# A change to a kernel

A Trainium2 kernel in raw Bass. Each change is traced through the code before it is run; then its result is given, and at the end why.

## The inputs

From the reference program:

~~~python
D_MODEL = 1024
BATCH = 1
SEQ = 512
DEPTH = 2
DEC_BATCH = 8
DEC_SEQ = 8
PAST_LEN = 1024
PAGE_SIZE = 128
N_AB = (DEPTH + 1) // 2
N_C = DEPTH // 2
HA = 4
DVA = D_MODEL // (2 * HA)
DQA = DVA // 2
HB = 4
DKB = D_MODEL // (2 * HB)
DVB = DKB
HC = 8
KVC = 2
DHC = D_MODEL // HC
HI = 8
DI = 64
HX = 4
DHX = D_MODEL // HX
N_MEM = 256
D_FF = 256 * ((8 * D_MODEL // 3 + 255) // 256)
CONV_W = 3
ROPE_THETA = 500000.0
ROT_DIV = 4
Q_BLOCK = 128
HGRN_CHUNK = 64
DSA_TOPK_MAX = 256
EPS = 1e-6
AB_SPLITS = (2 * HA * DQA, 2 * HA * DQA, HA * DVA, HB * DKB, HB * DKB, HB * DVB, HB * DVB)
C_SPLITS = (HC * DHC, KVC * DHC, KVC * DHC, HI * DI, DI, HI)
AB_WIDTH = sum(AB_SPLITS)
C_WIDTH = sum(C_SPLITS)
kernel_name = 'hybrid_diffattn_hgrn2_dsa_decode_step'
~~~

The reference program's inputs, by name, type and shape:

~~~text
x_prompt: float32 [1, 512, 1024]
x_sample: float32 [8, 8, 1024]
cache_diff_k: float32 [1, 80, 128, 4, 128]
cache_diff_v: float32 [1, 80, 128, 4, 128]
state_hgrn: float32 [1, 8, 4, 128, 128]
cache_dsa_k: float32 [1, 80, 128, 2, 128]
cache_dsa_v: float32 [1, 80, 128, 2, 128]
cache_dsa_ik: float32 [1, 80, 128, 64]
cache_mem_k: float32 [2, 8, 256, 4, 256]
cache_mem_v: float32 [2, 8, 256, 4, 256]
state_ffn_conv: float32 [2, 8, 2, 2816]
page_table: int32 [8, 8]
mem_prompt: float32 [1, 256, 1024]
norm_mix: float32 [2, 1024]
w_in_ab: float32 [1, 1024, 3584]
diff_lq1: float32 [1, 64]
diff_lk1: float32 [1, 64]
diff_lq2: float32 [1, 64]
diff_lk2: float32 [1, 64]
diff_subln: float32 [1, 128]
hgrn_lb_logits: float32 [2, 512]
hgrn_onorm: float32 [1, 128]
w_out_ab: float32 [1, 1024, 1024]
w_in_c: float32 [1, 1024, 2120]
idx_k_norm: float32 [1, 64]
w_out_c: float32 [1, 1024, 1024]
norm_x: float32 [2, 1024]
norm_mem: float32 [2, 1024]
w_xq: float32 [2, 1024, 1024]
w_xk: float32 [2, 1024, 1024]
w_xv: float32 [2, 1024, 1024]
w_xo: float32 [2, 1024, 1024]
norm_ffn: float32 [2, 1024]
w_ffn_in: float32 [2, 1024, 5632]
conv_ffn_w: float32 [2, 3, 2816]
conv_ffn_b: float32 [2, 2816]
w_ffn_out: float32 [2, 2816, 1024]
norm_final: float32 [1024]
~~~

## The kernel

This version passes the check below. Parts that the changes do not touch are left out, as marked.

~~~python
import math
import numpy as np
import concourse.bass as bass
from concourse import mybir
from contextlib import ExitStack
D = 1024
SEQ = 512
NB, TS = 8, 8
NSAMP = NB * TS
TOK = SEQ + NSAMP
NTILE = 5
PAST, PAGE = 1024, 128
NPAGE = PAST // PAGE
DEPTH = 2
H = 4
DFF = 2816
KC = D // 128
# ... lines 18 to 34 left out
def constants():
    c = np.zeros((128, NCONST), np.float32)
    def put(name, a):
        at, n = CONST[name]
# ... lines 39 to 43 left out
    off = np.arange(120)[None, :] - 56
# ... lines 45 to 79 left out
class Turns:
    def __init__(self, *banks):
        self.who, self.at = [], []
# ... lines 83 to 85 left out
    def add(self, w):
        self.who.append(w)
        self.at.append(self.banks[self.turn % len(self.banks)] if self.banks else None)
        self.turn += 1
        return len(self.who) - 1
    def before(self, n):
        return max((m for m in range(n) if self.at[m] == self.at[n]), default=None)
    def align(self, n, rest=0):
        while len(self.who) % n != rest:
            self.who.append(None)
# ... lines 96 to 111 left out
def build(nc, A, O):
    f32, bf16, u8, i32, f32r = (mybir.dt.float32, mybir.dt.bfloat16, mybir.dt.uint8, mybir.dt.int32, mybir.dt.float32r)
    ALU, ACT, AX = mybir.AluOpType, mybir.ActivationFunctionType, mybir.AxisListType
    NW, NV, NC_ = 5, 3, 3
    NBANK = 6
# ... lines 117 to 119 left out
    with ctx:
        ctx.enter_context(nc.allow_non_contiguous_dma(reason="narrow rows of small operands"))
        def sb(name, shape, dt=f32):
            return ctx.enter_context(nc.sbuf_tensor(name, shape, dt))
# ... lines 124 to 130 left out
        xT = sb("xT", [128, KC, TOK])
        rs = sb("rs", [128, TOK])
        def two(name, shape):
            with nc.sbuf_tensor(name, shape, f32) as plain:
                pass
            return plain, sb(name + "_r", shape, f32r)
        hT, hH = two("hT", [128, KC, TOK])
        xr, xL = two("xr", [128, KC, TOK])
# ... lines 139 to 145 stand in the diff
        small = sb("small", [128, 10])
        misc = sb("misc", [128, 64])
        stat = sb("stat", [128, 80])
        pt = sb("pt", [1, 64], i32)
        gs_t = sb("gs_t", [128, 80])
        edec_t = sb("edec_t", [128, 32])
# ... lines 152 to 170 left out
        def bank(n):
            return PS[:, (n % NBANK) * 512:(n % NBANK) * 512 + 512]
        FAT = 224
        FPIECES = ((0, 0, 288, FAT, True), (0, 288, TOK, 512, True), (1, 0, 224, 800, False), (1, 224, TOK, 1024, True))
        def fset(n):
            assert n % 3 == 0
            return PS[:, (n % NBANK) * 512:(n % NBANK) * 512 + 1536]
# ... lines 178 to 190 left out
        oflat = oT[:, :, :].rearrange("p c t -> p (c t)")
        hflat = hT[:, :, :].rearrange("p c t -> p (c t)")
        xflat = xr[:, :, :].rearrange("p c t -> p (c t)")
        def chunks(*parts):
            at = [(v, c) for v in parts for c in range(v.shape[1])]
            return lambda k: at[k][0][:, at[k][1], :]
        hX = chunks(hH[:, :, :]), chunks(xL[:, :, :])
        def plain(v):
            return v.bitcast(f32)
# ... lines 200 to 217 left out
        L = {
# ... lines 219 to 248 left out
            "c_tm": region(3328, 5, 1280), "v_c": region(9728, 5, 256), "kT_c": xflat[:, 0:2 * TOK].rearrange("p (c t) -> p c t", c=2), "qT_c": hT[:, :, :],
# ... lines 250 to 252 left out
            "yT": xr[:, :, :], "y": [hflat[:, D * i:D * i + D] for i in range(4)] + [oflat[:, 3072:3072 + D]],
        }
        def own_rows(g):
            return L["qzx"][:, :, 128 * g:128 * g + 160].rearrange("p c (b w) -> p c b w", w=40)[:, :, :, 0:8]
# ... lines 257 to 266 stand in the diff
        def mem_high(u):
# ... lines 268 to 280 stand in the diff
        NORMS = {"ab_out": (2, 4608, 5760), "xo0": (6, 7936, 9088), "down01": (1, 5760, 12672),
                 "c_out": (3, 5120, 6272), "xo1": (7, 7936, 9088), "down11": (8, 5760, 12672)}
        NORM_AT = {name: n for n, name in enumerate(NORMS)}
        C_PLACES = [C[:, i, :] for i in range(NC_)] + [spare[:, 0:2048], xflat[:, 0:2048], xflat[:, 2048:4096]]
        FIRST = 16 * 9
        ROWS = {"mem0": 16, "hgrn": 144, "ffn0": 192, "ikn": 224, "mem1": 224, "ffn1": 272}
        RULED = [(4, 0)] + [(i, 256 + 512 * i) for i in range(4)]
        JOBS_AP = [(i, h) for pair in ((0, 3), (1, 2)) for h in range(H) for i in pair]
# ... lines 289 to 301 left out
        w_free = sem("w_free")
        c_full = [sem(f"c_full{i}") for i in range(NP)]
        c_pool = [sem(f"c_pool{i}") for i in range(NC_)]
        c_free = sem("c_free")
        proj_done = sem("proj_done")
        proj_act = sem("proj_act")
        proj_dve = sem("proj_dve")
# ... lines 309 to 325 left out
        stores = sem("stores")
        kv_in = sem("kv_in")
        swapped = sem("swapped")
        v_moved = sem("v_moved")
# ... lines 330 to 336 stand in the diff
                                       "p_scores", "p_max", "p_exp", "p_probs", "p_out", "p_copied", "q_rot", "k_rot", "qz_built",
                                       "cq_rot", "ck_rot", "sel_ready", "qs_ready",
                                       "ik_mean", "ik_root", "ikd_ready", "ik_rot", "iq_rot", "iqd_ready", "srelu_used", "x_half", "x_half_copied")}
        stored = {}
        def halves(w, cols, nk=KC):
            v = w.rearrange("(k p) n -> p k n", p=128)
            ks = 4 if sum(z - a for a, z in cols) <= 256 else 2
            return [(v, k, min(ks, nk - k), cols) for k in range(0, nk, ks)]
        def slot_view(t, ring, n):
            _, _, nk, cols = stream[n]
            width = sum(z - a for a, z in cols)
            return t[:, n % ring, 0:nk * width].rearrange("p (k c) -> p k c", c=width)
        blk = lambda a, b, step=512: [[(i, min(i + step, b))] for i in range(a, b, step)]
        HALF = ((0, FH), (FH, FC))
        ORDER = {}
        stream = []
        def add(name, w, blocks, nk=KC):
            ORDER[name] = [halves(w, cols, nk) for cols in blocks]
            for b in ORDER[name]:
                stream.extend(b)
        def add_memory(l):
            add(f"xk{l}", A["w_xk"][l], blk(0, D))
            add(f"xv{l}", A["w_xv"][l], blk(0, D))
        add("a_in", A["w_in_ab"][0], blk(0, 1536))
# ... lines 361 to 367 stand in the diff
            for part, (a, z) in enumerate(HALF):
                add(f"up{l}{part}", A["w_ffn_in"][l], [[(128 * j, 128 * j + 128), (DFF + 128 * j, DFF + 128 * j + 128)]
                                                       for j in range(a, z)])
                add(f"down{l}{part}", A["w_ffn_out"][l][a * 128:z * 128, :], blk(0, D, 256), z - a)
        add_rest(0)
        iq, ik = ([b for b in halves(A["w_in_c"][0], [cols])] for cols in ((WC_IQ, WC_IK), (WC_IK, WC_END)))
        ORDER["c_idx"] = [iq[0:2] + ik + iq[2:4]]
        stream.extend(ORDER["c_idx"][0])
# ... lines 376 to 382 left out
        CL = []
# ... lines 384 to 403 left out
        LOADS, at = [], 0
# ... lines 405 to 410 left out
        def caches(slots, *args):
            nonlocal at
            first = len(CL)
# ... lines 414 to 417 left out
            LOADS.extend(run[:NC_] + early + run[NC_:])
        def rest(name, *names):
            nonlocal at
            at -= NW
            mark = len(LOADS)
            weights(name, *names)
            del LOADS[mark:mark + NW]
        def ffn(l):
# ... lines 426 to 432 stand in the diff
        rest("c_qkv", "xk1", "xv1")
        caches(dsa_slots)
        rest("c_out", "xq1")
        caches(cross_slots, 1)
        rest("xo1", *ffn(1))
        first_slot = {}
        for name, groups in ORDER.items():
# ... lines 440 to 451 left out
        def load_cache(eng, n, part):
            kind, b, first = CL[n]
# ... lines 454 to 456 left out
            slot = C_PLACES[at]
            if kind[0] == "m":
                src = A["cache_mem_" + kind[1]][int(kind[2]), b].rearrange("(m p) h d -> p m (h d)", p=128)
                eng.dma_start(slot.rearrange("p (m d) -> p m d", m=2), src).then_inc(c_full[at], 16)
# ... lines 461 to 470 left out
        def _(sp):
            def load_weights(n):
                v, k0, nk, cols = stream[n]
                if n >= NW:
                    sp.wait_ge(w_free, n - NW + 1)
                at = 0
                for a, b in cols:
                    sp.dma_start(slot_view(W, NW, n)[:, :, at:at + b - a], v[:, k0:k0 + nk, a:b]).then_inc(w_full[n % NW], 16)
                    at += b - a
            def small_operands():
                sp.dma_start(cst[:, 128:NCONST], A["consts"][:, 128:NCONST]).then_inc(first_in, 16)
                sp.dma_start(L["srow"][0:1, :], A["diff_subln"]).then_inc(first_in, 16)
                sp.dma_start(L["srow"][1:2, :], A["hgrn_onorm"]).then_inc(first_in, 16)
                sp.dma_start(L["srow"][2:10, :], A["hgrn_lb_logits"].rearrange("l (h k) -> (l h) k", h=H)).then_inc(first_in, 16)
                sp.dma_start(L["lev_in"], A["levels"]).then_inc(first_in, 16)
                for i, name in enumerate(("diff_lq1", "diff_lk1", "diff_lq2", "diff_lk2")):
                    sp.dma_start(L["lrow"][:, i, :], A[name].to_broadcast([128, 64])).then_inc(first_in, 16)
            sp.dma_start(cst[:, 0:128], A["consts"][:, 0:128]).then_inc(ident_in, 16)
            sp.dma_start(L["grow"][0:2, :], A["norm_mix"]).then_inc(mix_in, 16)
            for r, name in ((2, "norm_x"), (4, "norm_mem"), (6, "norm_ffn")):
                sp.dma_start(L["grow"][r:r + 2, :], A[name]).then_inc(gains_in, 16)
            for r in (8, 9):
                sp.dma_start(L["grow"][r:r + 1, :], A["norm_final"].unsqueeze(0)).then_inc(gains_in, 16)
            sp.dma_start(pt[0:1, :], A["page_table"].rearrange("b n -> (b n)").unsqueeze(0)).then_inc(pages_in, 16)
            for kind, n in LOADS:
                if kind == "w":
                    if n == 1:
                        sp.wait_ge(x_in[3], 16)
                    load_weights(n)
                    if n == NW - 1:
                        small_operands()
# ... lines 502 to 512 stand in the diff
            if n in POOL_SLOTS:
# ... lines 514 to 517 left out
        def _(pool):
            def rests(a, z):
                for n in range(a, z):
                    pool.wait_ge(hi_done, n + 1)
                    nc.gpsimd.tensor_tensor(slot_view(WL, NW, n), slot_view(W, NW, n), plain(slot_view(WH, NV, n)),
                                            ALU.subtract).then_inc(lo_pool, 1)
# ... lines 524 to 592 left out
        def _(pe):
# ... lines 594 to 601 left out
            def open_bank(who):
                n = pj.add(who)
                last = pj.last_use(n, NBANK)
                if last is not None:
                    w = pj.who[last]
                    pe.wait_ge(proj_act if w == "A" else proj_dve, pj.count(w, last + 1))
                return n
            def open_tr(who):
                n = tj.add(who)
                last = tj.before(n)
                if last is not None:
                    w = tj.who[last]
                    pe.wait_ge(tr_act if w == "A" else tr_dve, tj.count(w, last + 1))
# ... lines 615 to 627 left out
            def slots_of(b):
                for s, (_, k0, nk, _) in enumerate(b):
                    n = S["w"]
                    S["w"] += 1
                    split_ready(pe, n)
                    yield slot_view(WH, NV, n), slot_view(WL, NW, n), k0, nk, s == 0, s == len(b) - 1
            def project(name, src, tiles, who, ready=None, between=None):
                xh, xl = src
                for at, b in enumerate(ORDER[name]):
                    units = []
                    for wh, wl, k0, nk, first, last in slots_of(b):
# ... lines 639 to 641 left out
                        for u, (c0, rows) in enumerate(tiles):
# ... lines 643 to 645 left out
                            for k in range(nk):
                                if ready and at == 0:
                                    ready(u, k0 + k)
                                for e, (v, w) in enumerate(((xh, wh), (xh, wl), (xl, wh))):
                                    ins = mm(o, v(k0 + k)[:, c0:c0 + rows], w[:, k, :], start=first and k == 0 and e == 0,
                                             stop=last and k == nk - 1 and e == 2)
                            if last:
                                ins.then_inc(proj_done, 1)
                        if last:
# ... lines 655 to 682 stand in the diff
                pe.wait_ge(sq_added, 3 * NORM_AT[name] + 3)
                acc = two_chunks(NORMS[name][2])
# ... lines 685 to 757 left out
            def ap_scores(j, s):
                i, h = jobs[j]
                n = (i + 1) * 128
                for m in range(2):
                    r = slice(64 * m, 64 * m + 64)
                    mm(s[:, 512 * m:512 * m + n], qT[r, h, i * 128:i * 128 + 128], kT[r, h, 0:n], start=True, stop=False,
                       skip_group_check=True)
                for m in range(2):
                    ins = mm(s[:, 512 * m + n - 128:512 * m + n], identb[:, :], causalb[:, :], start=False, stop=True,
                             skip_group_check=True)
# ... lines 768 to 773 left out
            def as_scores(b, s):
# ... lines 775 to 781 left out
                for h in range(H):
                    ins = mm(s[32 * h:32 * h + 32, 1024:1088], qz[:, b, h, :], kT[:, h, SEQ:TOK], start=False, stop=True,
                             skip_group_check=True)
# ... lines 785 to 789 left out
            def as_values(b, s):
# ... lines 791 to 798 left out
                for h in range(H):
                    o = slice(32 * h, 32 * h + 32)
                    ins = mm(s[o, 0:128], PT[0:64, 8, o], a_v[0:64, 4, h * 128:h * 128 + 128], start=False, stop=True,
                             skip_group_check=True)
# ... lines 803 to 846 left out
            for b in range(NB):
# ... lines 848 to 852 left out
                own = sample_probs(b)
# ... lines 854 to 859 left out
                two = prompt_probs(2 * b + 1)
# ... lines 861 to 882 left out
            HQ, HK, EQ, ATT, KD, SS, ib = L["HQ"], L["HK"], L["B"], L["ATT"], L["KD"], L["SS"], L["ib"]
            def memory_slots():
                xh, xl = memX[0]
                for name in ("xk0", "xv0"):
                    for b in ORDER[name]:
                        banks = []
                        for wh, wl, k0, nk, first, last in slots_of(b):
# ... lines 890 to 898 left out
                            pe.drain().then_inc(w_free, 1)
                            yield
            memory = memory_slots()
            for n, h in enumerate(LEVELS):
                pe.wait_ge(handoff["qk_ready"], n + 1)
                for i, (c0, rows) in enumerate(COLS):
# ... lines 905 to 907 left out
                    if h >= 32:
# ... lines 909 to 913 left out
                        ins.then_inc(proj_done, 1)
# ... lines 915 to 919 left out
                    ins.then_inc(proj_done, 1)
                pe.drain().then_inc(handoff["qk_used"], 1)
# ... lines 922 to 927 left out
            t = open_tr("A")
# ... lines 929 to 949 stand in the diff
                         skip_group_check=True)
            ins.then_inc(proj_done, 1)
            def tile_out(i):
                u = open_bank("D")
                if i > 0:
                    pe.wait_ge(proj_dve, pj.count("D", held[i - 1] + 1))
                for e in range(H):
                    o = bank(u)[:, e * 128:e * 128 + 128]
                    ins = mm(o, ib[:, i, e * 128:e * 128 + 128], ATT[:, i, e, :], start=True, stop=i == 0)
                    if i > 0:
                        ins = mm(o, SS[:, i - 1, e, :], EQ[:, e, i * 128:i * 128 + 128], start=False, stop=True)
                ins.then_inc(proj_done, 1)
            def new_states(a):
                pe.wait_ge(handoff["vz_ready"], a + 1)
                for c in range(2):
                    u = [open_bank("D") for _ in range(2)]
                    for e in range(2):
                        r = slice(64 * e, 64 * e + 64)
                        mm(bank(u[e])[:, 0:512], L["KDs"][r, a, :], L["Vz"][r, a, 512 * c:512 * c + 512],
                           start=True, stop=True).then_inc(proj_done, 1)
            def head_means(k):
                rows = COLS[RULED[k][0]][1]
                pe.wait_ge(handoff["sq_done"], k + 1)
                t = open_tr("A")
                for e in range(H):
                    ins = mm(t[0:rows, 2 * e:2 * e + 2], L["sq"][:, k % 2, e * rows:(e + 1) * rows], const("ones")[:, 0:2],
                             start=True, stop=True)
                ins.then_inc(tr_done, 1)
            def head_spread(k):
                rows = COLS[RULED[k][0]][1]
# ... lines 980 to 988 stand in the diff
            new_states(1)
            tile_out(2)
            head_means(2)
            head_spread(1)
# ... lines 993 to 1007 stand in the diff
                        mean_over_features(before)
# ... lines 1009 to 1011 left out
                project_features(f"xq{l}", hX, "D", normed(before), memory)
                pe.drain().then_inc(handoff["cross_open"], 1)
# ... lines 1014 to 1038 left out
                def xs_keys():
# ... lines 1040 to 1044 left out
                    pe.drain().then_inc(c_free, 1)
# ... lines 1046 to 1146 left out
            ready = normed("down01")
# ... lines 1148 to 1153 left out
            def project_index():
                xh, xl = hX
# ... lines 1156 to 1270 left out
            def cp_scores(j):
# ... lines 1272 to 1275 left out
                for e in range(2):
                    h = 2 * hp + e
                    mm(PROMPT[:, 512 * e:512 * e + n], qT[:, h, i * 128:i * 128 + 128], kT[:, h // 4, 0:n], start=True, stop=False,
                       skip_group_check=True)
# ... lines 1280 to 1305 left out
            def cs_scores(p):
# ... lines 1307 to 1312 left out
                for part in ((0, 1), (2,)):
# ... lines 1314 to 1316 left out
                    for c in part:
                        e, a, z = bias[c]
                        r = slice(64 * e, 64 * e + 64)
                        mm(s[:, 512 * e + a:512 * e + z], L["expb"][r, p * 128:p * 128 + 128], L["sels"][r, a:z], start=True, stop=False,
                           skip_group_check=True)
# ... lines 1322 to 1333 left out
            def cs_values(bb):
# ... lines 1335 to 1339 left out
                for g, r in enumerate(rows):
                    ins = mm(out_bank(0)[r, :], PT[0:64, 8, r], v_tm[0:64, 4, g * 128:g * 128 + 128], start=False, stop=True,
                             skip_group_check=True)
# ... lines 1343 to 1356 left out
            for p in range(NB // 2):
# ... lines 1358 to 1366 left out
                own = cs_probs(p)
# ... lines 1368 to 1379 left out
                two = cp_probs(a + 1)
# ... lines 1381 to 1393 left out
                last = cp_probs(a + 3)
# ... lines 1395 to 1404 left out
        def _(act):
# ... lines 1406 to 1410 left out
            def ahead(k):
                while S["split"] < min(k, len(stream)):
                    n = S["split"]
                    S["split"] += 1
                    act.wait_ge(w_full[n % NW], w_target(n))
                    if n >= NV:
                        act.wait_ge(w_free, n - NV + 1)
                    fn(slot_view(WH, NV, n), slot_view(W, NW, n), ACT.Copy).then_inc(hi_done, 1)
# ... lines 1419 to 1493 left out
            def memory_rows(l):
                act.wait_ge(rows_in, ROWS[f"mem{l}"])
                squares_of(MEM_ROWS[l], COLS[0:2], MEM_JUNK[l], mem_ss, handoff["mem_sq"])
                first = len(tj.who)
# ... lines 1498 to 1633 left out
            fn(dsq, oT[:, 0:4, :], ACT.Square).then_inc(handoff["diff_sq"], 1)
# ... lines 1635 to 1644 left out
            act.wait_ge(handoff["f_ready"], 1)
            fn(L["QK"], L["B"], ACT.Ln).then_inc(handoff["logf"], 1)
            ahead(S["slot"] + 4)
            act.wait_ge(handoff["decay_d"], 1)
# ... lines 1649 to 1654 stand in the diff
            def keys_and_values(j):
                name, b = "kkvv"[j], j % 2
                if j == 0:
                    act.wait_ge(handoff["mem_rstd"], 1)
                if j == 2:
                    act.wait_ge(stores, 16 * S["stores"])
                for i in range(2):
                    fn(KV_OUT[0][:, i, 512 * b:512 * b + 512], tr("A"), ACT.Copy, scale=mem_rs[:, i:i + 1]).then_inc(tr_act, 1)
# ... lines 1663 to 1665 left out
            for n, h in enumerate(LEVELS):
# ... lines 1667 to 1672 left out
                ahead(min(first + 2 * n + 3, first + 16))
# ... lines 1674 to 1677 left out
            fn(L["B"], L["B"], ACT.Exp).then_inc(handoff["decay_e"], 1)
            keys_and_values(3)
# ... lines 1680 to 1693 stand in the diff
            def head_squares(k):
                n = pj.add("D")
                act.wait_ge(proj_done, pj.uses(n + 1))
                w = 4 * COLS[RULED[k][0]][1]
                fn(L["sq"][:, k % 2, 0:w], bank(n)[:, 0:w], ACT.Square).then_inc(handoff["sq_done"], 1)
            def head_roots(k):
                rows = COLS[RULED[k][0]][1]
                fn(L["osd"][0:rows, k, :], tr("A")[0:rows, 0:8:2], ACT.Sqrt, bias=eps_col[0:rows]).then_inc(tr_act, 1)
            def high(k):
                i, at = RULED[k]
                c0, rows = COLS[i]
                tr("D")
# ... lines 1706 to 1715 stand in the diff
            passed(4)
            head_squares(3)
            head_roots(2)
            high(1)
# ... lines 1720 to 1728 stand in the diff
                pj.align(3)
                for g, _ in enumerate(blocks(f"xq{l}")):
# ... lines 1731 to 1829 left out
            first = S["slot"]
# ... lines 1831 to 1993 left out
        def _(dve):
# ... lines 1995 to 1999 left out
            def ahead(k):
                while S["split"] < min(k, len(stream)):
                    n = S["split"]
                    S["split"] += 1
                    if n in POOL_SLOTS:
                        continue
                    dve.wait_ge(hi_done, n + 1)
                    v_.tensor_tensor(slot_view(WL, NW, n), slot_view(W, NW, n), plain(slot_view(WH, NV, n)), ALU.subtract).then_inc(lo_done, 1)
# ... lines 2008 to 2051 left out
            def pair():
                first = [pj.add("D") for _ in range(3)][0]
                dve.wait_ge(proj_done, pj.uses(first + 3))
                return fchunks(first)
# ... lines 2056 to 2068 left out
                    v_.tensor_tensor(mem_piece(memR[l], u), tr("D").rearrange("p (c t) -> p c t", c=4), gain, ALU.mult)\
# ... lines 2070 to 2078 left out
            def residual(name, after=None):
                pj.align(3)
                for b, _ in enumerate(blocks(name)):
                    both = xT[:, 2 * b:2 * b + 2, :]
# ... lines 2083 to 2276 left out
            HQ, HK, QK, B, ATT, SS = (L[k] for k in ("HQ", "HK", "QK", "B", "ATT", "SS"))
# ... lines 2278 to 2309 left out
            def attend_level(n, h):
                mask = levels[:, n, :]
                if n > 0:
                    dve.wait_ge(proj_dve, pj.count("D", len(pj.who)))
                for i, (c0, rows) in enumerate(COLS):
                    if i == 4 and h > 4:
                        continue
                    for v in banks("D", 1):
                        if h >= 32:
# ... lines 2319 to 2322 left out
                            ins.then_inc(proj_dve, 1)
                            continue
                        m = mask[0:rows, 0:rows].unsqueeze(1).to_broadcast([rows, H, rows])
                        v_.copy_predicated(ATT[0:rows, i, :, 0:rows], m,
                                           v[0:rows].rearrange("p (h t) -> p h t", h=H)[:, :, 0:rows]).then_inc(proj_dve, 1)
# ... lines 2328 to 2331 left out
            def decays(n):
# ... lines 2333 to 2339 left out
                v_.tensor_tensor(q[:, :, :, 0:h], anchor, cut(B)[:, :, :, 0:h], ALU.subtract).then_inc(handoff["decay_d"], 1)
# ... lines 2341 to 2346 left out
                v_.tensor_tensor(q[:, :, :, 0:h], q[:, :, :, 0:h], cut(HK)[:, :, :, 0:h], ALU.mult)\
                    .then_inc(handoff["qk_ready"], 1)
            decays(1)
            product(1)
            pass_by("b_values", 5)
            dve.wait_ge(proj_done, pj.uses(len(pj.who)))
            decays(2)
            attend_level(0, LEVELS[0])
            for n in range(2, len(LEVELS)):
                if n + 1 < len(LEVELS):
# ... lines 2357 to 2362 stand in the diff
                cut = lambda t: t[:, :, a:a + w * n].rearrange("p e (n s) -> p e n s", s=w)
                ins = v_.tensor_tensor(cut(KS), cut(B)[:, :, :, w - 1:w].to_broadcast([128, H, n, w]), cut(B), ALU.subtract)
# ... lines 2365 to 2374 left out
            dve.drain().then_inc(handoff["att_ready"], 1)
            for _ in range(8 + 5):
# ... lines 2377 to 2382 stand in the diff
                    if i == 0:
                        ins = v_.tensor_copy(SS[:, 0], new)
                    else:
                        dec = L["ends"][:, :, i:i + 1].to_broadcast([128, H, 128])
                        step(v_.tensor_tensor(SS[:, i], SS[:, i - 1], dec, ALU.mult))
                        ins = v_.tensor_tensor(SS[:, i], SS[:, i], new, ALU.add)
# ... lines 2389 to 2396 stand in the diff
                rows = COLS[i][1]
                return L["OB"][:, at:at + 4 * rows].rearrange("p (h t) -> p h t", h=H), slice(COLS[i][0], COLS[i][0] + rows), rows
            def gated(k):
                o, t, rows = by_head(k)
                dve.wait_ge(handoff["sq_done"], k + 1)
                for v in banks("D", 1):
                    v_.scalar_tensor_tensor(out=o, in0=v[:, 0:4 * rows].rearrange("p (h t) -> p h t", h=H), scalar=small[:, 1:2],
                                            in1=oT[:, 4:8, t], op0=ALU.mult, op1=ALU.mult).then_inc(proj_dve, 1)
            def rooted(k):
                rows = COLS[RULED[k][0]][1]
                tr("A")
                dve.wait_ge(tr_act, tj.count("A", len(tj.who)))
                r = L["ors"][0:rows, k, :]
                step(v_.reciprocal(r, L["osd"][0:rows, k, :]))
                v_.scalar_tensor_tensor(out=L["od"][0:rows, k % 2, 0:4 * rows].rearrange("p (h t) -> p h t", h=H),
                                        in0=ident[0:rows, 0:rows].unsqueeze(1).to_broadcast([rows, H, rows]), scalar=128.0,
                                        in1=r.unsqueeze(2).to_broadcast([rows, H, rows]), op0=ALU.mult, op1=ALU.mult)\
                    .then_inc(handoff["od_ready"], 1)
# ... lines 2415 to 2418 left out
            def o_rest(k):
                o, t, rows = by_head(k)
                dve.wait_ge(handoff["o_hi"], k + 1)
                v_.tensor_tensor(oL_ab[1][:, :, t], o, plain(oH[:, 4:8, t]), ALU.subtract).then_inc(handoff["onorm_done"], 1)
            def new_states(a):
                for c in range(2):
                    for e in range(2):
                        dve.wait_ge(handoff["s_dec"], 2 * a + e + 1)
                        for v in banks("D", 1):
# ... lines 2428 to 2436 stand in the diff
            new_states(1)
            gated(3)
            rooted(2)
            o_rest(0)
            ruled(1)
            gated(4)
# ... lines 2443 to 2454 stand in the diff
                pj.align(3)
                for g, _ in enumerate(blocks(f"xq{l}")):
                    if g == 0:
                        rstd_over_features()
                    v_.tensor_tensor(L["qxT"][:, 2 * g:2 * g + 2], pair(), over_features(), ALU.mult).then_inc(proj_dve, 3)
                    for _ in range(4 if g == 1 else 0):
                        tr("A")
                dve.drain().then_inc(handoff["q_ready"], 1)
# ... lines 2463 to 2548 left out
                for part, (first_chunk, _) in enumerate(HALF):
                    pj.align(3)
                    for j, _ in enumerate(blocks(f"up{l}{part}")):
                        both = pair()
# ... lines 2553 to 2599 left out
            first = S["slot"]
# ... lines 2601 to 2612 left out
                v_.tensor_tensor(mem_piece(memR[1], u), tr("D").rearrange("p (c t) -> p c t", c=4), gain, ALU.mult)\
# ... lines 2614 to 2699 left out
            def select(isc, out, rows, n, k):
                work, top, eq, rank = L["work"][0:rows, 0:n], L["top"][0:rows, :], L["eq"][0:rows, 0:n], L["rank"][0:rows, 0:n]
                c = L["cnt"][0:rows, :]
                src = isc
                for it in range(k // 8):
                    step(v_.max(out=top, in_=src))
                    if it < k // 8 - 1:
                        step(v_.match_replace(out=work, in_to_replace=top, in_values=src, imm_value=-3e38))
                        src = work
# ... lines 2709 to 2726 left out
            def largest(a, z):
                for it in range(a, z):
                    top, src = L["tops"][:, 8 * it:8 * it + 8], work if it else isc
# ... lines 2730 to 2754 left out
            mine, other, both, eq, rank = (L[name] for name in ("tops", "tops_other", "pairs", "eq", "rank"))
# ... lines 2756 to 2891 left out
    arrays, A, O = {}, {}, {}
# ... lines 2893 to 2895 left out
        A[name] = nc.dram_tensor(f"in_{name}", a.shape, mybir.dt.from_np(a.dtype), kind="ExternalInput").ap()
    for name, a in zip(("consts", "levels"), constants()):
        arrays[f"in_{name}"] = a
        A[name] = nc.dram_tensor(f"in_{name}", a.shape, mybir.dt.from_np(a.dtype), kind="ExternalInput").ap()
# ... lines 2900 to 2911 left out
~~~

## The check

Each version is built for the chip and then run in the instruction-level simulator with its race detector on. The run must end, and the outputs must be finite and agree with the reference within bounds. A version can fail by a data race, a semaphore race, a deadlock, NaN or inf, wrong values, a read of memory that it has not written, or a refusal by the build. The simulator fills memory that was never written with NaN and refuses most reads of bytes that still belong to an earlier tile.

## Change 1, to the kernel above

~~~diff
--- before.py
+++ after.py
@@ -139,7 +139,7 @@
         oT, oH = two("oT", [128, KC, TOK])
         W, WL = two("W", [128, NW, 1024])
         WH = sb("WH", [128, NV, 1024], f32r)
-        C = sb("C", [128, NC_, 2048])
+        C, C_r = two("C", [128, NC_, 2048])
         arena, arena_r = two("arena", [128, AW])
         spare, spare_r = two("spare", [128, 3072])
         gains = sb("gains", [128, 8, 10])
@@ -257,10 +257,9 @@
         aH, aL = (arena_r[:, at:at + FH * TOK].rearrange("p (c t) -> p c t", t=TOK) for at in (0, FH * TOK))
         def by_chunk(v, n):
             return v.rearrange("p (c t) -> p c t", c=n)
-        MEM_AT = (15360, 11008)
         memH = by_chunk(spare_r[:, 0:2048], 8)
-        memL, memR = ([(by_chunk(v[:, 2048:3072], 4), by_chunk(w[:, at:at + 1024], 4)) for at in MEM_AT]
-                      for v, w in ((spare_r, arena_r), (spare, arena)))
+        memL, memR = ([(by_chunk(v[:, 2048:3072], 4), by_chunk(w, 4)) for w in (c[:, 0, 0:1024], a[:, 11008:12032])]
+                      for v, c, a in ((spare_r, C_r, arena_r), (spare, C, arena)))
         memX = [(chunks(memH), chunks(*lo)) for lo in memL]
         def mem_piece(t, u):
             return t[u % 2][:, :, u // 2 * 128:u // 2 * 128 + 128]
@@ -268,13 +267,14 @@
             return memH[:, 4 * (u % 2):4 * (u % 2) + 4, u // 2 * 128:u // 2 * 128 + 128]
         MEM_ROWS = region(4608, 2, 1024), region(7336, 2, 1024)
         MEM_JUNK = region(6656, 1024), region(5288, 1024)
-        KV_OUT = [v.rearrange("p (m d) -> p m d", m=2) for v in (xflat[:, 2560:4608], oflat[:, 0:2048])]
-        KV_AT = {(0, "k"): KV_OUT[0], (0, "v"): KV_OUT[0], (1, "k"): KV_OUT[1], (1, "v"): KV_OUT[0]}
+        KV_OUT = [v.rearrange("p (m d) -> p m d", m=2) for v in (C[:, 2, :], oflat[:, 0:2048], xflat[:, 2560:4608])]
+        KV_AT = {(0, "k"): KV_OUT[0], (0, "v"): KV_OUT[0], (1, "k"): KV_OUT[1], (1, "v"): KV_OUT[2]}
         aX = chunks(aH), chunks(aL)
         def low(at, n):
             return arena_r[:, at:at + n * TOK].rearrange("p (c t) -> p c t", t=TOK)
         oL_ab, oL_x, oL_c = (low(14336, 4), low(6912, 4)), low(3328, KC), (low(7424, 4), low(14048, 4))
-        oX_ab, oX_x = (chunks(oH[:, :, :]), chunks(*oL_ab)), (chunks(oH[:, :, :]), chunks(oL_x))
+        oX_diff, oX_ab = (chunks(xL[:, 4:8, :]), chunks(oL_ab[0])), (chunks(oH[:, 4:8, :]), chunks(oL_ab[1]))
+        oX_x = chunks(oH[:, :, :]), chunks(oL_x)
         oX_c = chunks(oH[:, :, :]), chunks(*oL_c)
         def two_chunks(at):
             return region(at, 2, TOK)
@@ -330,7 +330,7 @@
         state_out = sem("state_out")
         handoff = {k: sem(k) for k in ("lam_in", "lam_e", "decay_d", "decay_e", "qk_ready", "qk_used", "f_ready", "logf",
                                        "relu_done", "relu_used", "isc_done", "silu_done", "prod_done", "act_hi", "rest_done", "h_hi", "o_raw", "o_hi",
-                                       "sq_done", "od_ready", "onorm_done", "gate_done", "wz_ready", "diff_sq", "diff_hi", "diff_lo", "diff_done",
+                                       "sq_done", "od_ready", "onorm_done", "gate_done", "wz_ready", "diff_sq", "diff_hi", "diff_lo", "kv_stored",
                                        "gates", "kd_ready", "eq_ready", "v_ready", "vz_ready", "s0_used", "s_dec", "att_ready", "states",
                                        "mem_sq", "mem_mean", "mem_root", "mem_rstd", "isc_out", "lists", "q_ready", "qz_ready", "cross_open",
                                        "s_scores", "s_max", "s_exp", "s_probs", "s_out", "s_copied",
@@ -361,7 +361,8 @@
         add("b_gates", A["w_in_ab"][0], blk(1536, 2560, 256) + blk(3072, 3584, 256))
         add("b_values", A["w_in_ab"][0], blk(2560, 3072))
         add_memory(0)
-        add("ab_out", A["w_out_ab"][0], blk(0, D, 256))
+        add("ab_diff", A["w_out_ab"][0][0:512, :], blk(0, D, 256), 4)
+        add("ab_out", A["w_out_ab"][0][512:1024, :], blk(0, D, 256), 4)
         def add_rest(l):
             add(f"xq{l}", A["w_xq"][l], blk(0, D, 256))
             add(f"xo{l}", A["w_xo"][l], blk(0, D, 256))
@@ -426,7 +427,7 @@
             return [f"up{l}0", f"down{l}0", f"up{l}1", f"down{l}1"]
         weights("a_in")
         caches(diff_slots)
-        rest("b_gates", "b_values", "xk0", "xv0", "ab_out", "xq0")
+        rest("b_gates", "b_values", "xk0", "xv0", "ab_diff", "ab_out", "xq0")
         caches(cross_slots, 0)
         rest("xo0", *ffn(0), "c_idx")
         caches(lambda: CL.extend([("ik", p, 0) for p in range(NB // 2)]))
@@ -502,11 +503,13 @@
                     continue
                 if n == 0:
                     sp.wait_ge(pages_in, 16)
+                if CL[n] == ("mk0", 0, 0):
+                    sp.wait_ge(handoff["kv_stored"], 1)
                 if CL[n][0][0] == "m" and place(n) == NC_:
                     sp.wait_ge(handoff["cross_open"], int(CL[n][0][2]) + 1)
                 load_cache(sp, n, 0)
         at_slot = lambda name: next(n for n, e in enumerate(stream) if e is ORDER[name][0][0])
-        POOL_RUNS = (at_slot("xk0"), at_slot("ab_out")), (at_slot("c_qkv") + 2, at_slot("c_out"))
+        POOL_RUNS = (at_slot("xk0"), at_slot("ab_diff") + 1), (at_slot("c_qkv") + 2, at_slot("c_out"))
         POOL_SLOTS = [n for a, z in POOL_RUNS for n in range(a, z)]
         def split_ready(eng, n):
             pooled = sum(1 for m in POOL_SLOTS if m <= n)
@@ -655,28 +658,30 @@
                             pe.drain().then_inc(w_free, 1)
                         else:
                             ins.then_inc(w_free, 1)
-            def project_features(name, src, who, ready=None, between=None):
+            def feature_block(b, src, who, ready=None):
                 pj.align(3)
                 xh, xl = src
+                u = [open_bank(who) for _ in range(3)][0]
+                for wh, wl, k0, nk, first, last in slots_of(b):
+                    for piece, (c, t0, t1, off, opens) in enumerate(FPIECES):
+                        o = fset(u)[:, off:off + t1 - t0]
+                        for k in range(nk):
+                            if ready and piece == 0:
+                                ready(k0 + k)
+                            for e, (v, w) in enumerate(((xh, wh), (xh, wl), (xl, wh))):
+                                ins = mm(o, w[:, k, c * 128:c * 128 + 128], v(k0 + k)[:, t0:t1],
+                                         start=opens and first and k == 0 and e == 0,
+                                         stop=last and k == nk - 1 and e == 2, skip_group_check=True)
+                    if last:
+                        ins.then_inc(proj_done, 3)
+                        pe.drain().then_inc(w_free, 1)
+                    else:
+                        ins.then_inc(w_free, 1)
+            def project_features(name, src, who, ready=None, between=None):
                 for at, b in enumerate(ORDER[name]):
                     if between:
                         between(at)
-                    u = [open_bank(who) for _ in range(3)][0]
-                    for wh, wl, k0, nk, first, last in slots_of(b):
-                        for piece, (c, t0, t1, off, opens) in enumerate(FPIECES):
-                            o = fset(u)[:, off:off + t1 - t0]
-                            for k in range(nk):
-                                if ready and at == 0 and piece == 0:
-                                    ready(k0 + k)
-                                for e, (v, w) in enumerate(((xh, wh), (xh, wl), (xl, wh))):
-                                    ins = mm(o, w[:, k, c * 128:c * 128 + 128], v(k0 + k)[:, t0:t1],
-                                             start=opens and first and k == 0 and e == 0,
-                                             stop=last and k == nk - 1 and e == 2, skip_group_check=True)
-                        if last:
-                            ins.then_inc(proj_done, 3)
-                            pe.drain().then_inc(w_free, 1)
-                        else:
-                            ins.then_inc(w_free, 1)
+                    feature_block(b, src, who, None if at else ready)
             def normed(name):
                 return lambda k: pe.wait_ge(x_lo, 8 * NORM_AT[name] + k + 1)
             def mean_over_features(name):
@@ -929,21 +934,27 @@
             for a in range(2):
                 ins = tp(t[:, a * 128:a * 128 + 128], L["KSs"][:, 128 * a:128 * a + 128], ident)
             ins.then_inc(tr_done, 1)
+            def diff_block(b):
+                feature_block(ORDER["ab_diff"][b], oX_diff, "D")
+            pe.wait_ge(handoff["diff_hi"], 1)
+            pe.wait_ge(handoff["diff_lo"], 1)
+            diff_block(0)
             wait_tr()
-            held = [open_bank("D") for _ in range(5)]
+            held = [open_bank("D") for _ in range(4)]
+            for i in range(4):
+                for e in range(H):
+                    ins = mm(bank(held[i])[:, e * 128:e * 128 + 128], KD[:, i, e, :], ib[:, i, e * 128:e * 128 + 128],
+                             start=True, stop=True)
+                ins.then_inc(proj_done, 1)
+            own_bank = open_bank("D")
             pe.wait_ge(handoff["eq_ready"], 1)
             pe.wait_ge(rows_in, ROWS["hgrn"])
-            own = lambda e: bank(held[4])[:, e * 64:e * 64 + 64]
+            own = lambda e: bank(own_bank)[:, e * 64:e * 64 + 64]
             for e in range(H):
                 for b in range(NB):
                     mm(own(e)[:, 8 * b:8 * b + 8], L["S0"][:, b, e, :], EQ[:, e, SEQ + 8 * b:SEQ + 8 * b + 8],
                        start=e == 0 and b == 0, stop=False, skip_group_check=True)
             pe.drain().then_inc(handoff["s0_used"], 1)
-            for i in range(4):
-                for e in range(H):
-                    ins = mm(bank(held[i])[:, e * 128:e * 128 + 128], KD[:, i, e, :], ib[:, i, e * 128:e * 128 + 128],
-                             start=True, stop=True)
-                ins.then_inc(proj_done, 1)
             pe.wait_ge(handoff["att_ready"], 1)
             for e in range(H):
                 ins = mm(own(e), ib[0:64, 4, e * 128:e * 128 + 128], ATT[0:64, 4, e, 0:64], start=False, stop=e == H - 1,
@@ -980,9 +991,10 @@
                 pe.wait_ge(handoff["od_ready"], k + 1)
                 t = open_tr("D")
                 mm(t[:, 0:4 * rows], const("ones", rows), L["od"][0:rows, k % 2, 0:4 * rows], start=True, stop=True).then_inc(tr_done, 1)
+            tile_out(0)
+            diff_block(1)
+            head_means(0)
             new_states(0)
-            tile_out(0)
-            head_means(0)
             tile_out(1)
             head_means(1)
             head_spread(0)
@@ -993,15 +1005,12 @@
             tile_out(3)
             head_means(3)
             head_spread(2)
+            diff_block(2)
             head_means(4)
             head_spread(3)
             head_spread(4)
-            def own_ready(k):
-                if k < 4:
-                    pe.wait_ge(handoff["diff_done"], 1)
-                else:
-                    pe.wait_ge(handoff["onorm_done"], len(RULED))
-            project_features("ab_out", oX_ab, "D", own_ready)
+            diff_block(3)
+            project_features("ab_out", oX_ab, "D", lambda k: pe.wait_ge(handoff["onorm_done"], len(RULED)))
             def cross_and_ffn(l, before):
                 def memory(at):
                     if at == 1:
@@ -1649,6 +1658,7 @@
             fn(L["QK"], L["QK"], ACT.Exp).then_inc(handoff["decay_e"], 1)
             copies("b_values", COLS, [((lambda i: L["ib"][:, i, :]), 512)], hrs)
             act.drain().then_inc(handoff["v_ready"], 1)
+            fn(xL[:, 4:8, :], oT[:, 0:4, :], ACT.Copy).then_inc(handoff["diff_hi"], 1)
             for g in range(8):
                 load(L["S0"][:, g], A["state_hgrn"][0, g].rearrange("h k v -> k h v"))
             first = S["slot"]
@@ -1680,14 +1690,10 @@
             S["slot"] += 16
             for i in range(4):
                 tr_copy("A", L["KD"][:, i, :, :], view=lambda t: t.rearrange("p (h k) -> p h k", h=H))
+                if i == 1:
+                    ahead(S["slot"] + 1)
             tr_copy("A", L["KDs"], view=lambda t: t[:, 0:256].rearrange("p (e k) -> p e k", e=2))
             ahead(S["slot"] + 3)
-            act.wait_ge(stores, 16 * S["stores"])
-            fn(xL[:, 4:8, :], oT[:, 0:4, :], ACT.Copy).then_inc(handoff["diff_hi"], 1)
-            for i in range(4):
-                pj.add("D")
-            act.wait_ge(handoff["diff_lo"], 1)
-            fn(oH[:, 0:4, :], plain(xL[:, 4:8, :]), ACT.Copy).then_inc(handoff["diff_done"], 1)
             def passed(count):
                 for _ in range(count):
                     pj.add("D")
@@ -1706,10 +1712,16 @@
                 act.wait_ge(tr_dve, tj.count("D", len(tj.who)))
                 fn(oH[:, 4:8, c0:c0 + rows], L["OB"][:, at:at + 4 * rows].rearrange("p (h t) -> p h t", h=H), ACT.Copy)\
                     .then_inc(handoff["o_hi"], 1)
+            pj.align(3)
+            passed(3)
+            passed(4)
             head_squares(0)
+            ahead(S["slot"] + 4)
+            head_squares(1)
+            passed(3)
+            head_roots(0)
+            ahead(S["slot"] + 5)
             passed(4)
-            head_squares(1)
-            head_roots(0)
             head_squares(2)
             head_roots(1)
             high(0)
@@ -1720,9 +1732,16 @@
             head_squares(4)
             head_roots(3)
             high(2)
+            pj.align(3)
+            passed(3)
             head_roots(4)
+            ahead(S["slot"] + 6)
             high(3)
             high(4)
+            passed(3)
+            S["slot"] += 4
+            act.wait_ge(stores, 16 * S["stores"])
+            act.drain().then_inc(handoff["kv_stored"], 1)
             fetch_memory(0)
             residual("ab_out")
             def cross_and_ffn(l):
@@ -2357,6 +2376,9 @@
                     decays(n + 1)
                 product(n)
                 attend_level(n - 1, LEVELS[n - 1])
+                if n == 4:
+                    dve.wait_ge(handoff["diff_hi"], 1)
+                    v_.tensor_tensor(oL_ab[0], oT[:, 0:4, :], plain(xL[:, 4:8, :]), ALU.subtract).then_inc(handoff["diff_lo"], 1)
             dve.wait_ge(handoff["qk_used"], len(LEVELS) - 1)
             KS = L["QK2"]
             for w, n, a in ((128, 4, 0), (TS, NB, SEQ)):
@@ -2377,6 +2399,11 @@
                 tr("A")
             S["slot"] += 16
             ahead(S["slot"] + 3)
+            def diff_block(b):
+                pj.align(3)
+                both = xT[:, 2 * b:2 * b + 2, :]
+                v_.tensor_tensor(both, both, pair(), ALU.add).then_inc(proj_dve, 3)
+            diff_block(0)
             for i in range(4):
                 for v in banks("D", 1):
                     new = v.rearrange("p (h v) -> p h v", h=H)
@@ -2389,8 +2416,6 @@
                     ins.then_inc(proj_dve, 1)
                     dve.wait_ge(proj_dve, pj.count("D", len(pj.who)))
             dve.drain().then_inc(handoff["states"], 1)
-            dve.wait_ge(handoff["diff_hi"], 1)
-            v_.tensor_tensor(oL_ab[0], oT[:, 0:4, :], plain(xL[:, 4:8, :]), ALU.subtract).then_inc(handoff["diff_lo"], 1)
             dve.wait_ge(handoff["gates"], 6)
             def by_head(k):
                 i, at = RULED[k]
@@ -2428,9 +2453,12 @@
                             s = L["S0"][:, 4 * c:4 * c + 4, 2 * a + e, :]
                             v_.tensor_tensor(s, s, v.rearrange("p (b v) -> p b v", b=4), ALU.add).then_inc(proj_dve, 1)
             gated(0)
+            ahead(S["slot"] + 4)
+            gated(1)
+            diff_block(1)
+            rooted(0)
+            ahead(S["slot"] + 5)
             new_states(0)
-            gated(1)
-            rooted(0)
             gated(2)
             rooted(1)
             ruled(0)
@@ -2443,12 +2471,16 @@
             rooted(3)
             o_rest(1)
             ruled(2)
+            diff_block(2)
             rooted(4)
+            ahead(S["slot"] + 6)
             o_rest(2)
             ruled(3)
             o_rest(3)
             ruled(4)
             o_rest(4)
+            diff_block(3)
+            S["slot"] += 4
             dve.drain().then_inc(handoff["states"], 1)
             residual("ab_out")
             def cross_and_ffn(l):
~~~

### Trace

1. Hunks in order.
- `C` becomes a plain/f32r pair with `C_r`.
- `memL[0]`/`memR[0]` move from arena 15360 to `C[:, 0, 0:1024]`.
- `KV_OUT[0]` moves to `C[:, 2, :]`; the old xflat range becomes `KV_OUT[2]`, used by `(1, "v")`.
- `oX_diff` is (`xL[:, 4:8]`, `oL_ab[0]`); `oX_ab` keeps four chunks.
- Semaphore `diff_done` is replaced by `kv_stored`.
- Weight `ab_out` is split into `ab_diff` (rows 0:512) and `ab_out` (rows 512:1024).
- SP waits on `kv_stored` before `("mk0", 0, 0)`; `POOL_RUNS` gains one slot.
- PE gets `feature_block`; four `diff_block`s are threaded through the HGRN tail; the own bank is opened after the held ones.
- ACT writes `xL[:, 4:8]` early and gains `passed`, `ahead` and `kv_stored`.
- DVE writes `oL_ab[0]` at n == 4 and adds diff blocks to `xT`.

2. Weight slots. `halves` takes ks = 4 for 256 columns, so with nk = 4 each block is one slot of 4*256 = 1024 floats. `ab_diff` is 4 slots and `ab_out` 4, against 8 before. `xk0` and `xv0` are 2 blocks of 4 slots each, 16 in all. After `S["slot"] += 16` the cursor s is ab_diff's first slot, and the later `S["slot"] += 4` reaches ab_out. The consumption count agrees.

3. PSUM turns on PE, counted from the aligned start 0: diff0 is 0-2, held 3-6, own 7, `tile_out(0)` 8, diff1 9-11, `new_states(0)` 12-15, `tile_out(1)` 16, `new_states(1)` 17-20, tile 2 is 21, tile 3 is 22, 23 is padding, diff2 24-26, diff3 27-29, ab_out from 30.
ACT: align, `passed(3)` 0-2, `passed(4)` 3-6, squares 0 at 7, squares 1 at 8, `passed(3)` 9-11, `passed(4)` 12-15, squares 2 at 16, `passed(4)` 17-20, squares 3 at 21, squares 4 at 22, align to 24, 24-26, 27-29.
DVE: pair 0-2, four banks 3-6, gated 0 and 1 at 7 and 8, diff1 9-11, states 12-15, gated 2 at 16, states 17-20, gated 3 and 4 at 21 and 22, align, 24-26, 27-29. All three ledgers match, and the own tile is k = 0 in each.

4. Transpose turns. PE opens means 0, 1, spread 0, means 2, spread 1, means 3, spread 2, means 4, spread 3, 4. ACT takes roots 0, 1, high 0, roots 2, high 1, roots 3, high 2, roots 4, high 3, 4. Same order; DVE's rooted/ruled sequence also fits.

5. Can the bank waits form a cycle? Held turn 6 reuses bank 0, so it needs DVE's `diff_block(0)` add. DVE reaches that after `att_ready` and `ahead(S["slot"] + 3)`, which needs ACT's hi of slot s+2. ACT makes it after the KDs copy, whose transposes PE issues before diff0. Own turn 7 reuses bank 1, freed by the same add. diff1 reuses banks 3-5, freed by DVE's state loop over held 0-2. `tile_out(0)` at turn 8 reuses bank 2, freed by diff0. diff2 reuses banks 0-2 after turns 18-20. No cycle shows. One cycle would exist if DVE waited on `s0_used` before diff0, since PE now raises it after the held banks; lines 2365-2374 are left out, so nothing printed shows such a wait.

6. Split ring, NV = 3. ACT's `ahead(S["slot"] + 1)` after KD copy 1 needs `w_free` >= s-2; `keys_and_values(3)` has already consumed the last memory block. Slot s+3 needs `w_free` >= s+1: diff0's drain gives it before `head_squares(0)` can finish. Slot s+4 needs s+2: PE runs diff1 before `head_means(0)`, and ACT asks after `head_roots(0)`. Slot s+5 needs s+3: diff2 precedes `head_means(4)`, and ACT asks after `head_roots(4)`. DVE's matching `ahead` calls wait on hi counts that ACT raises without needing DVE work that comes later. diff1 needs lo of s+1 and diff2 that of s+2, both from `ahead(S["slot"] + 3)`; diff3 needs s+3, from `ahead(S["slot"] + 4)` ahead of `gated(1)`.

7. Slot s itself is pooled: DVE skips it through `continue`, and `at_slot("ab_diff") + 1` includes it. Pool's loop over the runs and the body of `split_ready` are left out; both read `POOL_SLOTS`/`POOL_RUNS` by name where printed.

8. Does the early `xL[:, 4:8]` write hit live data? b_values read `xL` as hX low, but ACT has copied every b_values bank and so waited for those matmuls. The old `KV_OUT[0]` at 2560:4608 is gone from there. 2304:2560 remains; its tenant, if any, is in left-out lines. `oT[:, 0:4]` is the normed diff output, and ACT has since waited for DVE's `f_ready` and `decay_d`. The f32r output rounds the operand, and `oL_ab[0]` subtracts `plain(xL)`, so the high and low parts add up to oT.

9. `oL_ab[0]` spans arena 14336 to 16640. Old memL/memR lay at 15360:16384 and PE still reads memL during the levels; that move to `C` is what clears the overlap. The remainder of this range during levels is in left-out region lines. PE waits for `diff_hi` and `diff_lo` before diff0. DVE's wait on `diff_hi` at n == 4 depends on ACT work before its level loop, so it cannot stall.

10. `C` reuse. KV rows go to `C[:, 2, :]` after b_values, past the diff attention whose output was squared already. `memR[0]` in `C[:, 0]` is written at a call in left-out lines. The next tenant is mk0: SP waits for `kv_stored`, which ACT raises after `act.wait_ge(stores, 16 * S["stores"])` and after all memory blocks were evacuated. That covers both the store DMAs and PE's reads of `C_r`. LOADS places these caches after the xq0 weights, whose ring waits already need diff and ab_out slots, so SP's wait starves no earlier weight. Places 4 and 5 in xflat still stand behind `cross_open`.

11. `sq` ping-pong: `head_squares(2)` overwrites buffer 0 after `head_roots(0)`, hence after the mean matmul read it. Buffer 1 is first used by squares 1. Closed.

12. Arithmetic and same-engine reuse. Each diff block adds to two chunks of `xT`; `residual("ab_out")` reads them afterwards. The Trainium skill's VectorE page warns that a same-engine read after write is not safe by program order; `dve.drain().then_inc(handoff["states"], 1)` stands between diff3 and the residual. Row halves 0:512 and 512:1024 sum to the old product. `onorm_done` at 5 is still waited on before ab_out. `skip_group_check` matmuls open each bank through the same FPIECES flags.

13. Weighing: ledgers, ring waits and handoffs agree on every printed line. The riskiest new access is mk0's load over KV rows in `C[:, 2, :]`, closed by `sp.wait_ge(handoff["kv_stored"], 1)`. What remains is unseen tenancy of arena 14336:15360 and 16384:16640, and the timing of the `memR[0]` write. The forecast is a pass.

Verdict before the run: it passes the check (chance of passing: 72 in 100).

### Result

The version passed the check. It also gave the right result on a Trainium2 chip.

## Why change 1 passed

A near version failed with a data race:

~~~text
RaceCondition: Single-core race (core 0)
WRITE(xr_r) without proper synchronization with prior op READ(xr_r) which is PE instruction #1997, but this WRITE is only synchronized with PE instructions through #1964.
Prior Instruction I-8026 :  PE Matmult out=[dt.float32@PS_set+1536:[[4096, 128], [1, 512]]] in=[dt.float32r@WH_set+2048:[[3072, 128], [1, 512]], dt.float32r@xr_r_set+2304:[[4608, 128], [1, 128]]] start_tensor_calc=False stop_tensor_calc=False tile_size=(128, 128) tile_position=(0, 0) 
[cut]
~~~

From that version to this one:

~~~diff
--- before.py
+++ after.py
@@ -1657,7 +1657,7 @@
             act.wait_ge(handoff["decay_d"], 1)
             fn(L["QK"], L["QK"], ACT.Exp).then_inc(handoff["decay_e"], 1)
-            fn(xL[:, 4:8, :], oT[:, 0:4, :], ACT.Copy).then_inc(handoff["diff_hi"], 1)
             copies("b_values", COLS, [((lambda i: L["ib"][:, i, :]), 512)], hrs)
             act.drain().then_inc(handoff["v_ready"], 1)
+            fn(xL[:, 4:8, :], oT[:, 0:4, :], ACT.Copy).then_inc(handoff["diff_hi"], 1)
             for g in range(8):
                 load(L["S0"][:, g], A["state_hgrn"][0, g].rearrange("h k v -> k h v"))
@@ -2369,6 +2369,4 @@
             product(1)
             pass_by("b_values", 5)
-            dve.wait_ge(handoff["diff_hi"], 1)
-            v_.tensor_tensor(oL_ab[0], oT[:, 0:4, :], plain(xL[:, 4:8, :]), ALU.subtract).then_inc(handoff["diff_lo"], 1)
             dve.wait_ge(proj_done, pj.uses(len(pj.who)))
             decays(2)
@@ -2379,4 +2377,7 @@
                 product(n)
                 attend_level(n - 1, LEVELS[n - 1])
+                if n == 4:
+                    dve.wait_ge(handoff["diff_hi"], 1)
+                    v_.tensor_tensor(oL_ab[0], oT[:, 0:4, :], plain(xL[:, 4:8, :]), ALU.subtract).then_inc(handoff["diff_lo"], 1)
             dve.wait_ge(handoff["qk_used"], len(LEVELS) - 1)
             KS = L["QK2"]
~~~

The easiest place to break is ACT's write of `xL[:, 4:8, :]`, because the same bytes are the low half of the projection input. Chunks 4 to 7 of `xr_r` start at element 4 * 576 = 2304. The message names a PE read of `xr_r_set+2304`, 128 columns, with 512 weight columns from `WH_set`. That is the shape of tile 0 of a 512-wide `project` block, and `b_values` is the 512-wide projection moved relative to the write, so it is very likely the named matmul.

In the near version the write stood before `copies("b_values", ...)`, where ACT had synchronized only through PE instruction #1964, while the read is #1997. Here the line stands after `copies("b_values", COLS, ...)` and `act.drain().then_inc(handoff["v_ready"], 1)`. Each copy needs its bank finished, and PE matmuls complete in program order (the Trainium skill, TensorE page), so the last reads of `xL` are over before the write. The deciding rule is the message's: a write must be synchronized with the prior read of the same bytes. The code supplies the order. The helper's own wait is left out, but the pass agrees with it.

The ledgers also hold: diff blocks take turns 0-2, 9-11, 24-26 and 27-29 on PE, ACT and DVE alike.

The trace in hindsight. The forecast was right. Step 8 decided it: "ACT has copied every b_values bank and so waited for those matmuls" is exactly the protection that the near version lacked. Steps 3, 5 and 6 recount correctly. Step 8 left any other tenant of 2304:2560 open, step 9 arena 14336:15360 and 16384:16640, step 10 the time of the `memR[0]` write, steps 5 and 7 a possible `s0_used` wait and Pool's loop; all rested on left-out lines. The simulator's pass settles these for the checker, and the chip run separately gave the right result. Step 10's place of the caches in `LOADS` was partly inferred, since `weights` and part of `caches` are left out.

To carry over. When a copy into a buffer reused from a projection's operand is moved earlier or added, find the last matmul that reads those bytes and check that the writing engine is already synchronized with it, as here by having waited for that projection's final output bank.
